# A change to a kernel

A Trainium2 kernel in raw Bass. Each change is traced through the code before it is run; then its result is given, and at the end why.

## The inputs

From the reference program:

~~~python
D_MODEL = 1024
BATCH = 1
SEQ = 128
DEPTH = 1
DEC_BATCH = 1
DEC_SEQ = 256
PAST_LEN = 128
GRID_W = 64
D_CONV = D_MODEL
D_RNN = D_MODEL
N_RNN_HEADS = 8
RNN_HEAD_DIM = D_RNN // N_RNN_HEADS
CONV_MIX_W = 3
CONV_MIX_LEFT = 1
RNN_CONV_W = 4
RNN_CONV_LEFT = 2
RG_C = 8.0
N_GROUPS = 4
EXPERTS_PER_GROUP = 8
N_EXPERTS = N_GROUPS * EXPERTS_PER_GROUP
TOP_K = 2
D_EXPERT = 512
EPS = 1e-6
D_IN = 3 * D_CONV + 2 * D_RNN + 2 * D_MODEL
IN_SPLITS = (D_CONV, 2 * D_CONV, 3 * D_CONV, 3 * D_CONV + D_RNN, 3 * D_CONV + 2 * D_RNN,
             3 * D_CONV + 2 * D_RNN + D_MODEL)
F32 = jnp.float32
kernel_name = 'hybrid_conv_rglru_hmoe_diffusion_step'
~~~

The reference program's inputs, by name, type and shape:

~~~text
x_prompt: float32 [1, 128, 1024]
x_sample: float32 [1, 256, 1024]
state_rnn: float32 [1, 1, 2, 1024]
c: float32 [1, 1024]
c_ctx: float32 [1024]
w_ada: float32 [1, 1024, 6144]
b_ada: float32 [1, 6144]
g_norm1: float32 [1, 1024]
g_norm2: float32 [1, 1024]
w_in: float32 [1, 1024, 7168]
conv_w: float32 [1, 3, 1024]
w_conv_out: float32 [1, 1024, 1024]
rnn_conv_w: float32 [1, 4, 1024]
rnn_conv_b: float32 [1, 1024]
w_gate_a: float32 [1, 2, 8, 128, 128]
b_gate_a: float32 [1, 2, 1024]
w_gate_x: float32 [1, 2, 8, 128, 128]
b_gate_x: float32 [1, 2, 1024]
lam: float32 [1, 2, 1024]
w_rnn_out: float32 [1, 1024, 1024]
w_o: float32 [1, 1024, 1024]
w_router_group: float32 [1, 1024, 4]
b_router_group: float32 [1, 4]
w_router_expert: float32 [1, 1024, 32]
b_router_expert: float32 [1, 32]
w1: float32 [1, 32, 1024, 512]
w3: float32 [1, 32, 1024, 512]
w2: float32 [1, 32, 512, 1024]
g_final: float32 [1024]
~~~

## The kernel

This version passes the check below. Parts that the changes do not touch are left out, as marked.

~~~python
from contextlib import ExitStack
import concourse.bass as bass
from concourse import mybir
F32 = mybir.dt.float32
F32R = mybir.dt.float32r
U32 = mybir.dt.uint32
I32 = mybir.dt.int32
ALU = mybir.AluOpType
ACT = mybir.ActivationFunctionType
AX_X = mybir.AxisListType.X
P = 128
EPS = 1e-6
RG_C = 8.0
GRID_W = 64
def layer_program(nc, x_prompt, x_sample, state_rnn, c, c_ctx, w_ada, b_ada, g_norm1, g_norm2, w_in,
# ... lines 16 to 18 left out
    D = w_o.shape[1]
    NP_TOK = x_prompt.shape[1]
    NS_TOK = x_sample.shape[1]
    T = NP_TOK + NS_TOK
    TT = T // P
    KD = D // P
    NG = w_router_group.shape[2]
    NE = w_router_expert.shape[2]
    EG = NE // NG
    FE = w1.shape[3]
    JF = FE // P
    assert NP_TOK == P and D == 1024 and FE == 512 and NS_TOK % GRID_W == 0
    CW = 512
# ... lines 32 to 38 stand in the diff
    GAP = 3
    S0 = NP_TOK + GAP
    TG = S0 + NS_TOK
    ROWS = NS_TOK // GRID_W
    CG = 1 + NP_TOK + 1 + ROWS * (GRID_W + 1)
    CAP = 80
    OB = 4
    OC = (T - CAP) // OB
    OT = OB * OC
    assert CAP + OT == T
    FEW = 40
    BADA, CCTX, CSMP, GN1, GN2, STF, STB = 0, 48, 56, 64, 72, 80, 88
    CVW, RCW, RCB, BGA, BGX, LAM, NPAR = 96, 120, 152, 160, 176, 192, 208
    NPA = 96
# ... lines 53 to 58 stand in the diff
    wro_v = w_rnn_out[0].rearrange("(k p) n -> p k n", p=P)
    wo_v = w_o[0].rearrange("(k p) n -> p k n", p=P)
# ... lines 61 to 64 left out
    stream, chunks = [], []
# ... lines 66 to 78 left out
    W_IN = [("xr", 0), 0, ("xr", 1), ("c", 0), 1, ("v", 0), ("b", 0), 2, ("g", 0), ("c", 1), 3, ("v", 1),
            ("b", 1), ("g", 1), ("ma", 0), ("ma", 1), ("mb", 0), ("mb", 1)]
    START = [("par", 0), ("par", 1), ("adaR", 0), ("xT", 0), ("xT", 1), ("xT", 2), ("xT", 3), ("adaR", 1),
             ("adaC", 0), ("xT", 4), ("xT", 5), ("xT", 6), ("xT", 7), ("adaR", 2), ("adaC", 1),
# ... lines 83 to 110 stand in the diff
        def sem(name):
            return ctx.enter_context(nc.semaphore(name))
        CHUNK = 4 * KD * CW
# ... lines 114 to 125 left out
        def over(name, region, shape, dt=F32, offset=0):
            return nc.alloc_sbuf_tensor_at(name, shape, dt, offset=base[region] + offset)
# ... lines 128 to 135 left out
        assert 4 * 2 * KD * T <= sizes["ra"] and 8 * KD * T <= sizes["gw"] + sizes["cp"]
        xcy = over("xcy", "xcy", [P, KD * TG])
        hg = over("hg", "hg", [P, KD * T])
# ... lines 139 to 145 stand in the diff
        ident = sb("ident", [P, P])
        ones = sb("ones", [P, P])
# ... lines 148 to 159 stand in the diff
        stc = sb("stc", [P, 16])
        stat = sb("stat", [P, 3, 3, TT])
        wr = sb("wr", [P, KD, NG + NE])
# ... lines 163 to 173 left out
        counts = sb("counts", [P, NE], I32)
        count_of = [sb(f"count_of{s}", [1, 1], I32) for s in range(2)]
        cmax = sb("cmax", [P, 1])
# ... lines 177 to 183 stand in the diff
        pick = oh[:, 0:n_oh].rearrange("p (t k e) -> p t k e", t=TT, k=2)
        tok_oh = oh[:, n_oh:2 * n_oh].rearrange("p (t k e) -> p t k e", t=TT, k=2)
        both = oh[:, 2 * n_oh:2 * n_oh + TT * NE].rearrange("p (t e) -> p t e", t=TT)
# ... lines 187 to 189 left out
        gw = gate_w[:, :].rearrange("p (x d h j) -> p x d h j", x=2, d=2, h=KD)
        G1, A2, B2 = mod_sb[:, 0], mod_sb[:, 1], mod_sb[:, 2]
# ... lines 192 to 201 left out
        SA = lru[:, 0:KD * T].rearrange("p (k t) -> p k t", k=KD)
# ... lines 203 to 205 left out
        G2 = cp[:, 0:2 * D].rearrange("p (c d) -> p c d", c=2)
        gfin = cp[:, 2 * D:3 * D]
        gtmp = xrp[:, :, 0:T]
        xrp_f = xrp[:, :, :].rearrange("p b t -> p (b t)")
# ... lines 210 to 216 stand in the diff
        h2 = xcy[:, 0:2 * D].rearrange("p (b d) -> p b d", b=2)
        h2T = xcy[:, 2 * D:3 * D].rearrange("p (k t) -> p k t", k=KD)
        row_junk = lru[:, 2 * D + 2 * FE + 2 * QUART:3 * D + 2 * FE + 2 * QUART]
# ... lines 220 to 233 left out
        yg = ring[:, 0:TT, :].rearrange("p b (k d) -> p b k d", k=KD * CW // D)
        o_rows = ring[:, 3, 0:TT * D].rearrange("p (b d) -> p b d", b=TT)
# ... lines 236 to 245 stand in the diff
        x_in = sem("x_in")
        x_again = sem("x_rows_again")
        gate_w_in = sem("gate_w_in")
# ... lines 249 to 254 stand in the diff
        mean_ready = sem("mean_ready")
# ... lines 256 to 260 left out
        ya_split = sem("ya_split")
# ... lines 262 to 271 left out
        conv_done = sem("conv_done")
# ... lines 273 to 280 stand in the diff
        h2_ready = sem("h2_ready")
# ... lines 282 to 295 left out
        moe_hi = sem("moe_hi_ready")
# ... lines 297 to 330 left out
        o_slots = sem("overflow_slots")
# ... lines 332 to 337 stand in the diff
        block = ctx.enter_context(nc.Block())
        def wait_tile(eng, name):
            eng.wait_ge(tile_done, N_OF[name] + 1)
        def wait_read(eng, name):
# ... lines 342 to 396 stand in the diff
            eng.tensor_tensor(pair[:, 1], src, pair[:, 0].bitcast(F32), ALU.subtract).then_inc(done, 1)
# ... lines 398 to 405 stand in the diff
            if kind == "ada":
                return ada_v[:, :, CW * half:CW * (half + 1)]
# ... lines 408 to 412 left out
        def slot_k(n):
            return ring[:, n % SLOTS, :].rearrange("p (k n) -> p k n", k=KD)
        moe_slots = [ring[:, 0, :], ring[:, 1, :], gate_w[:, :], ring[:, 2, :], ring[:, 3, :], slot5[:, :]]
        moe_landed = [landed[0], landed[1], landed[4], landed[2], landed[3], landed[5]]
        MSUBS = SUBS + 1
        assert MSUBS == 4 and 4 * NSPLIT % SUBS == 0
        def slot_of(c):
            return (c - 1) % MSLOTS
        def moe_count(i, c):
            before_moe = 0 if slot_of(c) in (2, 5) else N1 // SLOTS
# ... lines 423 to 429 left out
        def moe_write_lo(eng, i, c, js=range(4)):
            for j in js:
                sub = moe_sub(j)
                eng.wait_ge(moe_hi, quarters_before(i, c) + j + 1)
                eng.tensor_tensor(sub[:, 1, :], moe_slots[slot_of(c)][:, j * QUART:(j + 1) * QUART],
                                  sub[:, 0, :].bitcast(F32), ALU.subtract).then_inc(moe_lo, 1)
        @block.sync
        def _(eng):
            def rows_of(dst, src, sem_):
                eng.dma_start(dst, src).then_inc(sem_, 16)
# ... lines 440 to 451 left out
            for n, (kind, half) in enumerate(chunks):
# ... lines 453 to 457 left out
                if n == 8:
                    eng.wait_ge(consts, 2)
# ... lines 460 to 462 left out
                if n == 6:
                    for x, src in enumerate((w_gate_a, w_gate_x)):
                        for d in range(2):
                            eng.dma_start(gw[:, x, d, :, :], src[0, d].rearrange("h i j -> i h j"))\
                                .then_inc(gate_w_in, 16)
# ... lines 468 to 478 stand in the diff
                        wait_chunk_used(eng, N1 - SLOTS + (0, 1, None, 2, 3)[slot_of(c)])
# ... lines 480 to 528 left out
        def _(eng):
# ... lines 530 to 534 left out
            eng.affine_select(out=before[:, :], in_=ones[:, :], compare_op=ALU.is_gt, fill=0.0,
                              base=0, pattern=[[1, P]], channel_multiplier=-1).then_inc(consts, 1)
            eng.iota(iota[:, :], pattern=[[1, T]], base=0, channel_multiplier=0,
                     allow_small_or_imprecise_dtypes=True).then_inc(consts, 1)
            eng.iota(tok[:, :], pattern=[[P, TT]], base=0, channel_multiplier=1,
                     allow_small_or_imprecise_dtypes=True).then_inc(consts, 1)
            def gather(e, s, all_rows=False):
# ... lines 542 to 545 left out
                def rows(n):
# ... lines 547 to 553 left out
                with eng.If(count > FEW):
# ... lines 555 to 561 stand in the diff
            eng.wait_ge(flag_ready, 1)
# ... lines 563 to 604 left out
        def _(eng):
            def open_tile(name):
                n = N_OF[name]
                if n >= BANKS:
                    eng.wait_ge(bank_free[n % BANKS], n // BANKS)
                return bank[n % BANKS]
            def transpose_params(j):
                rows = (NPA, NPAR - NPA)[j]
                ps = open_tile(("par", j))
                eng.wait_ge(params_in[j], 16 * (7 if j == 0 else 6))
                eng.transpose(ps[:, 0:rows], par_rows[0:rows, j, :], ident[0:rows, 0:rows])\
                    .then_inc(tile_done, 1)
            def transpose_x(k):
                ps = open_tile(("xT", k))
                eng.wait_ge(xs_ready, TT)
                for t in range(TT):
                    mm = eng.transpose(ps[:, t * P:(t + 1) * P], xs[:, t, k * P:(k + 1) * P], ident[:, :])
# ... lines 622 to 654 stand in the diff
                    q = quarter_of(kind, CT * half + m)
                    _, pair = quarter(q)
                    wait_split(eng, q)
                    for k in range(KD):
# ... lines 659 to 662 left out
                        mm = eng.matmul(ps[:, 0:T], pair[:, 0, k, :], x[:, 0, k, :],
                                        start=False, stop=(k == KD - 1))
                    mm.then_inc(tile_done, 1)
            def gates(b):
                for h in (2 * b, 2 * b + 1):
                    eng.wait_ge(xc_ready, h + 1)
                    for d in range(2):
                        for x in range(2):
                            ps = open_tile(("gate", h, d, x))
                            eng.matmul(ps[:, 0:TG], gw[:, x, d, h, :], xc[:, h, :],
                                       start=True, stop=True).then_inc(tile_done, 1)
            eng.wait_ge(consts, 6)
# ... lines 675 to 677 left out
            for n, item in enumerate(W_IN):
                if isinstance(item, int):
                    if item == 0:
                        eng.wait_ge(gate_w_in, 64)
# ... lines 682 to 696 stand in the diff
            def out_rows(t, half):
                ps = open_tile(("wo", t, half))
                n = C_OF[("wo", half)]
                wait_chunk(eng, n)
                for k in range(KD):
                    if t == 0 and half == 0:
                        eng.wait_ge(merged_ready, k + 1)
                    mm = eng.matmul(ps[:, :], SA[:, k, t * P:(t + 1) * P], slot_k(n)[:, k, :],
                                    start=(k == 0), stop=(k == KD - 1))
                mm.then_inc(tile_done, 1)
            def transpose_h2(t, half):
                ps = open_tile(("h2T", t, half))
                eng.wait_ge(h2_ready, 2 * t + half + 1)
                for m in range(4):
                    k = 4 * half + m
                    mm = eng.transpose(ps[:, m * P:(m + 1) * P], h2[:, t % 2, k * P:(k + 1) * P], ident[:, :])
                mm.then_inc(tile_done, 1)
            def route(t):
# ... lines 715 to 718 left out
                for k in range(KD):
                    mm = eng.matmul(ps[:, 0:NG + NE], h2T[:, k, :], wr[:, k, :],
# ... lines 721 to 819 left out
            with eng.If(most > CAP):
# ... lines 821 to 831 left out
                with eng.Fori(0, NE) as e:
# ... lines 833 to 843 left out
                    for j in range(JF):
                        eng.wait_ge(o_z, e * JF + j + 1)
                        for m in range(2):
                            w = ring[:, m, :].rearrange("p (k n) -> p k n", k=KD)
                            for k in range(KD):
                                mm = eng.matmul(bank[2 + m][:, 0:OT], w[:, k, j * P:(j + 1) * P],
# ... lines 850 to 854 left out
                    for b in range(OB):
                        eng.wait_ge(o_y, e * (2 * OB) + 2 * b + 1)
                        for half in range(2):
                            for j in range(JF):
                                mm = eng.matmul(bank[4 + half][0:OC, :], oz[:, j, b * OC:(b + 1) * OC],
                                                w[:, j, half * 512:(half + 1) * 512],
                                                start=(j == 0), stop=(j == JF - 1))
                        mm.then_inc(o_down, 1)
        @block.scalar
        def _(eng):
# ... lines 865 to 869 left out
            def tile(name):
                n = N_OF[name]
                eng.wait_ge(tile_done, n + 1)
# ... lines 873 to 903 stand in the diff
                eng.dma_start(dst, src).then_inc(sem_, 16)
# ... lines 905 to 919 left out
            eng.wait_ge(mean_ready, 1)
# ... lines 921 to 937 stand in the diff
            eng.wait_ge(pads_zero, 2)
# ... lines 939 to 946 left out
            def gate_sigmoids(b):
                if b >= 1:
                    eng.wait_ge(batch_done, b)
                for h in (2 * b, 2 * b + 1):
                    for d in range(2):
                        for x, (dst, bias) in enumerate(((r_b, BGA), (i_b, BGX))):
                            ps, free = tile(("gate", h, d, x))
                            col = bias + d * KD + h
                            eng.activation(dst[:, d, h % 2, :], ps[:, 0:TG], ACT.Sigmoid,
                                           bias=pT[:, col:col + 1]).then_inc(free, 1)
# ... lines 957 to 977 left out
            def copy_c(half):
                for m in range(CT):
# ... lines 980 to 982 left out
                    eng.activation(cpad[:, m, 1:1 + NP_TOK], ps[:, 0:NP_TOK], ACT.Copy)
                    eng.activation(cpad[:, m, 2 + NP_TOK:].rearrange("p (r q) -> p r q", r=ROWS)[:, :, 0:GRID_W],
# ... lines 985 to 990 stand in the diff
                    ps, free = tile(("g", k))
                    if k >= 2:
                        eng.wait_ge(hg_ready, k - 1)
                    else:
# ... lines 995 to 1000 stand in the diff
            copy_xr(0)
# ... lines 1002 to 1015 left out
            gate_exps(1)
# ... lines 1017 to 1023 stand in the diff
            gate_roots(2)
            gelus(0)
            copy_c(1)
            gate_sigmoids(3)
            gate_exps(3)
# ... lines 1029 to 1035 stand in the diff
                for k in range(KD):
# ... lines 1037 to 1045 stand in the diff
            for k in range(KD):
                feed_behind("yb", k)
                if k == 2:
                    for kk in range(KD):
                        wait_read(eng, ("b", kk))
# ... lines 1051 to 1067 stand in the diff
            eng.dma_start(state_new[0, 0].rearrange("d (k p) -> (d k) p", p=P), st_sb)\
                .then_inc(state_out, 16)
            def route_copies(t):
                for half in range(2):
# ... lines 1072 to 1074 left out
                    eng.activation(h2T[:, 4 * half:4 * half + 4, :].rearrange("p k t -> p (k t)"),
                                   ps[:, :], ACT.Copy).then_inc(free, 1)
# ... lines 1077 to 1090 left out
            def hi(i, c, js=range(4)):
                for j in js:
                    q = quarters_before(i, c) + j
# ... lines 1094 to 1100 stand in the diff
                    eng.activation(moe_sub(j)[:, 0, :], moe_slots[slot_of(c)][:, j * QUART:(j + 1) * QUART],
                                   ACT.Copy).then_inc(moe_hi, 1)
            hi(0, 1)
# ... lines 1104 to 1117 left out
            def z_hi(e):
                eng.wait_ge(zT_done, e + 1)
                eng.activation(zT_hl[:, 0, 0:JF * CAP], bank[6][:, 0:JF * CAP], ACT.Copy).then_inc(zT_a, 1)
# ... lines 1121 to 1194 left out
        def _(eng):
# ... lines 1196 to 1200 left out
            def tile(name):
# ... lines 1202 to 1207 stand in the diff
                for j, (a, b) in enumerate(((0, NPA), (NPA, NPAR))):
                    ps, free = tile(("par", j))
                    eng.tensor_copy(pT[:, a:b], ps[:, 0:b - a]).then_inc(free, 1)
                    wait_read(eng, ("par", j))
            def mean_square(norm, sl):
                eng.tensor_scalar(stat[:, norm, 1, sl], stat[:, norm, 0, sl], 1.0 / D, EPS,
                                  ALU.mult, ALU.add).then_inc(mean_ready, 1)
# ... lines 1215 to 1218 left out
            for t in range(TT):
                eng.tensor_scalar(xs[:, t, :], x_in_rows[:, t, :], stat[:, 0, 0, t:t + 1], None, ALU.mult)\
# ... lines 1221 to 1258 stand in the diff
                last = eng.scalar_tensor_tensor(out=A1[:, :, cnd], in0=mod[:, KD:2 * KD, cnd], scalar=1.0,
                                                in1=pT[:, GN1:GN1 + KD], op0=ALU.add, op1=ALU.mult)
# ... lines 1261 to 1265 left out
            for k in range(KD + 1):
                if k < KD:
                    wait_read(eng, ("xT", k))
                    for cnd, (a, b) in enumerate(((0, NP_TOK), (NP_TOK, T))):
                        last = eng.tensor_scalar(xTr[:, k, a:b], xTr[:, k, a:b], A1[:, k, cnd:cnd + 1],
                                                 mod[:, k, cnd:cnd + 1], ALU.mult, ALU.add)
                    last.then_inc(h_whole, 1)
# ... lines 1273 to 1373 left out
            def times_gelu(half):
                for m in range(CT):
                    k = CT * half + m
                    n = N_OF[("g", k)]
                    eng.wait_ge(bank_free[n % BANKS], n // BANKS + 1)
# ... lines 1379 to 1391 left out
            gate_inputs(1)
# ... lines 1393 to 1409 stand in the diff
                eng.tensor_tensor(SB[:, k, :], ps[:, 0:T], SB[:, k, :], ALU.mult).then_inc(free, 1)
# ... lines 1411 to 1413 left out
            for k in range(KD):
                ps, free = tile(("ya", k))
                wait_read(eng, ("ma", k))
                eng.tensor_tensor(SA[:, k, :], ps[:, 0:T], SA[:, k, :], ALU.mult).then_inc(free, 1)
# ... lines 1418 to 1430 stand in the diff
                    cols = slice(half * CW, (half + 1) * CW)
                    ps, free = tile(("wo", t, half))
                    eng.tensor_tensor(wo_tmp, ps[:, :], G1[:, cnd, cols], ALU.mult).then_inc(free, 1)
                    eng.wait_ge(free, N_OF[("wo", t, half)] // BANKS + 1)
# ... lines 1435 to 1440 left out
            def norm2(t):
                cnd = 0 if t == 0 else 1
                eng.wait_ge(rms_ready, t + 2)
                then(eng.reciprocal(stat[:, 1, 0, t:t + 1], stat[:, 1, 2, t:t + 1]))
                if t >= 2:
                    eng.wait_ge(h2_out[t - 2], 16)
                    eng.wait_ge(tile_done, N_OF[("h2T", t - 2, 1)] + 1)
                halves = [slice(a, a + CW) for a in range(0, D, CW)]
                for cols in halves:
                    last = eng.scalar_tensor_tensor(out=h2[:, t % 2, cols], in0=x_rows[:, t, cols],
# ... lines 1451 to 1496 left out
            def place(t):
# ... lines 1498 to 1503 left out
                for k in range(2):
                    last = eng.tensor_scalar(rank_oh[:, t, k, :], iota[:, 0:CAP], rank[:, t, k:k + 1],
                                             None, ALU.is_equal)
                last.then_inc(onehots_ready, 1)
            def slots(t):
                eng.scalar_tensor_tensor(out=main_w[:, t, :], in0=rank[:, t, :], scalar=float(CAP),
                                         in1=wts[:, t, :], op0=ALU.is_lt, op1=ALU.mult)
                then(eng.tensor_scalar(slot_f[:, t, :], rank[:, t, :], float(CAP - 1), None, ALU.min))
# ... lines 1512 to 1520 stand in the diff
            norm2(0)
# ... lines 1522 to 1533 left out
            eng.reduce_max(cmax[:, :], ps[:, 0:NE], AX_X).then_inc(free, 1)
# ... lines 1535 to 1597 left out
            y_half(0, quarters_before(PAIRS, 0), (PAIRS - 1) * 16)
# ... lines 1599 to 1604 stand in the diff
                                              op0=ALU.mult, op1=ALU.add))
                then(eng.tensor_tensor(y0, y0, G2[:, 0 if t == 0 else 1, :], ALU.mult))
                eng.tensor_tensor(x_rows[:, t, :], x_rows[:, t, :], y0, ALU.add).then_inc(done, 1)
# ... lines 1608 to 1686 left out
def kernel(**inputs):
# ... lines 1688 to 1693 left out
    for name in _INS:
        a = _np.ascontiguousarray(inputs[name])
        arrays[f"in_{name}"] = a
        args.append(nc.dram_tensor(f"in_{name}", a.shape, _mybir.dt.from_np(a.dtype), kind="ExternalInput").ap())
    d = inputs["c"].shape[1]
    outs = [inputs["x_prompt"].shape, inputs["x_sample"].shape, (inputs["x_prompt"].shape[0], 1, 2, d)]
    for i, shape in enumerate(outs):
        args.append(nc.dram_tensor(f"out_{i}", shape, _mybir.dt.float32, kind="ExternalOutput").ap())
# ... lines 1702 to 1704 left out
~~~

## The check

Each version is built for the chip and then run in the instruction-level simulator with its race detector on. The run must end, and the outputs must be finite and agree with the reference within bounds. A version can fail by a data race, a semaphore race, a deadlock, NaN or inf, wrong values, a read of memory that it has not written, or a refusal by the build. The simulator fills memory that was never written with NaN and refuses most reads of bytes that still belong to an earlier tile.

## Change 1, to the kernel above

~~~diff
--- before.py
+++ after.py
@@ -32,7 +32,6 @@
     CT = CW // P
     SLOTS = 4
     MSLOTS = 6
-    ASUBS = 5
     SUBS = 3
     QUART = KD * CW // 4
     BANKS = 6
@@ -53,6 +52,7 @@
     h2_dram = nc.dram_tensor("h2_rows", [T, D], F32).ap()
     y_dram = nc.dram_tensor("expert_rows", [NE * CAP, D], F32).ap()
     oy_dram = nc.dram_tensor("overflow_rows", [NE * OT, D], F32).ap()
+    mod_dram = nc.dram_tensor("modulation_rows", [2 * 4 * KD, P], F32).ap()
     ada_v = w_ada[0].rearrange("(k p) n -> p k n", p=P)
     win_v = w_in[0].rearrange("(k p) n -> p k n", p=P)
     wco_v = w_conv_out[0].rearrange("(k p) n -> p k n", p=P)
@@ -83,28 +83,34 @@
              ("adaR", 3), ("adaC", 2), ("adaC", 3)]
     stream += START
     chunks += [("ada", j) for j in range(4)]
+    ADA_AFTER = {("v", 0): 4, ("b", 0): 5, ("g", 0): 6, ("c", 1): 7, ("v", 1): 8, ("b", 1): 9, ("g", 1): 10,
+                 ("ma", 0): 11}
     for item in W_IN:
         if isinstance(item, int):
             add_gates(item)
         else:
             add_chunk(*item)
+            if item in ADA_AFTER:
+                j = ADA_AFTER[item]
+                if j > 4:
+                    stream.append(("adaC", j - 1))
+                chunks.append(("ada", j))
+                stream.append(("adaR", j))
+    stream += [("adaC", 11), ("modT",)]
     for kind in ("yb", "ya"):
         add_chunk(kind, 0)
         add_chunk(kind, 1)
-    for j in range(4, 12):
-        chunks.append(("ada", j))
-        stream.append(("adaR", j))
-        if j > 4:
-            stream += [("adaB", j - 1, 0), ("adaB", j - 1, 1)]
-    stream += [("adaB", 11, 0), ("adaB", 11, 1), ("state",)]
+    stream += [("state",)]
     NSPLIT = len(chunks)
     chunks += [("wo", 0), ("wo", 1)]
     stream += WO_ON
     N_OF = {s: n for n, s in enumerate(stream)}
     C_OF = {s: n for n, s in enumerate(chunks)}
+    SPLIT = [n for n in range(NSPLIT) if chunks[n][0] != "ada"]
+    NQ = 4 * len(SPLIT)
     N1 = len(chunks)
     PAIRS = NE // 2
-    assert len(N_OF) == len(stream) and N1 % SLOTS == 0
+    assert len(N_OF) == len(stream) and N1 % SLOTS == 0 and NQ % SUBS == 0
     with ExitStack() as ctx:
         def sb(name, shape, dt=F32):
             return ctx.enter_context(nc.sbuf_tensor(name, shape, dt))
@@ -139,7 +145,6 @@
         lru = over("lru", "lru", [P, 4 * 4 * TG])
         xrp = over("xrp", "xrp", [P, 2, TG + 3])
         subs = over("subs", "sub", [P, SUBS, 2, QUART], F32R)
-        subs_more = over("subs_more", "gw", [P, ASUBS - SUBS, 2, QUART], F32R)
         sub3 = over("sub3", "lru", [P, 2, QUART], F32R, offset=4 * (2 * D + 2 * FE))
         oh = sb("oh", [P, 2 * TT * 2 * NE + TT * NE + TT * 2 * CAP])
         pT = sb("pT", [P, NPAR])
@@ -148,12 +153,10 @@
         before = sb("before", [P, P])
         iota = sb("iota", [P, T])
         tok = sb("tok", [P, TT])
-        cvec = sb("cvec", [P, KD, 2])
-        cst_all = sb("cst", [P, 4 * KD + P], F32R)
-        selc = sb("selc", [5, 2])
-        selv = sb("selv", [5, 2])
-        selb = sb("selb", [5, 2, P])
+        cvec = sb("cvec", [P, KD, 32])
+        selc = sb("selc", [P, 2])
         mod = sb("mod", [P, 2 * KD, 2])
+        mod2 = sb("mod2", [P, 2, 4, KD])
         A1 = sb("A1", [P, KD, 2])
         sp = sb("sp", [P, 6, 16])
         rate = sb("rate", [P, 2, 16])
@@ -177,7 +180,6 @@
         flag = sb("flag", [P, 1], I32)
         oidx = [sb(f"oidx{b}", [OC, 1], U32) for b in range(OB)]
         bank = [ctx.enter_context(nc.psum_tensor(f"bank{i}", [P, 512], F32)) for i in range(BANKS + 1)]
-        cst = cst_all[:, 0:4 * KD].rearrange("p (k n) -> p k n", k=KD)
         x_in_rows = xcy[:, 0:TT * D].rearrange("p (t d) -> p t d", t=TT)
         oh_u = oh[:, :].bitcast(U32)
         n_oh = TT * 2 * NE
@@ -210,7 +212,9 @@
         wo_tmp = xrp_f[:, 0:CW]
         par_rows = xrp_f[:, 0:2 * P].rearrange("p (j n) -> p j n", j=2)
         ABUF = 4
-        arow = xcy[0:5, 0:ABUF * CW].rearrange("p (s n) -> p s n", s=ABUF)
+        arow = xcy[:, 0:ABUF * CW].rearrange("p (s n) -> p s n", s=ABUF)
+        arow_late = oh[:, 0:CW]
+        mod_rows = xrp_f[0:2 * 4 * KD, CW:CW + P]
         st_sb = xrp_f[0:16, CW + P:CW + 2 * P]
         le = xrp_f[:, CW:CW + TT * NE].rearrange("p (t e) -> p t e", t=TT)
         rank_m = xrp_f[:, 0:2 * NE].rearrange("p (k e) -> p k e", k=2)
@@ -236,10 +240,8 @@
         o_junk = ring[:, 3, TT * D:(TT + 1) * D]
         landed = [sem(f"chunk_landed{s}") for s in range(MSLOTS)]
         hi_ready = sem("hi_ready")
-        lo_v = sem("lo_by_vector")
         lo_p = sem("lo_by_gpsimd")
         act_hi = sem("activation_hi")
-        ada_quarter = sem("ada_quarter_used")
         tile_done = sem("tile_done")
         bank_free = [sem(f"bank_free{s}") for s in range(BANKS)]
         params_in = [sem("params_a_in"), sem("params_b_in")]
@@ -249,6 +251,7 @@
         router_in = sem("router_in")
         consts = sem("consts")
         cvec_ready = sem("cvec_ready")
+        cvec_zero = sem("cvec_zero")
         lam_exp = sem("lam_exp")
         rate_ready = sem("rate_ready")
         ssq_ready = sem("ssq_ready")
@@ -273,8 +276,9 @@
         hg_ready = sem("hg_ready")
         merged_ready = sem("merged_ready")
         selectors = sem("selectors")
-        arow_bias_in = [sem(f"ada_bias_in{s}") for s in range(ABUF)]
-        gn2_in = sem("g_norm2_in")
+        gain_ready = sem("norm2_gain_ready")
+        mod_out = sem("modulation_out")
+        mod_in = [sem(f"modulation_in{v}") for v in range(4)]
         gfin_in = sem("g_final_in")
         state_out = sem("state_out")
         x1_ready = sem("x1_ready")
@@ -332,6 +336,7 @@
         o_yg_in = [sem(f"overflow_yg_in{t}") for t in range(TT)]
         o_added = sem("overflow_added")
         y_rows = y_dram.rearrange("(e r) d -> e r d", e=NE)
+        mod_rows_v = mod_dram.rearrange("(c v k) p -> c v (k p)", c=2, v=4)
         oy_rows = oy_dram.rearrange("(e r) d -> e r d", e=NE)
         oslot_f, oslot_u, over_w = slot_f, oh_u[:, 0:TT * 2].rearrange("p (t k) -> p t k", t=TT), \
             oh[:, TT * 2:TT * 4].rearrange("p (t k) -> p t k", t=TT)
@@ -342,55 +347,19 @@
             n = N_OF[name]
             eng.wait_ge(bank_free[n % BANKS], n // BANKS + 1)
         def quarter_of(kind, tile_):
-            return 4 * C_OF[(kind, tile_ // CT)] + tile_ % CT
+            return 4 * SPLIT.index(C_OF[(kind, tile_ // CT)]) + tile_ % CT
         def quarter(q):
-            n, m = q // CT, q % CT
-            pair = subs[:, sub_of(q)] if sub_of(q) < SUBS else subs_more[:, sub_of(q) - SUBS]
-            if chunks[n][0] == "ada":
-                return slot_k(n)[:, 2 * m:2 * m + 2, :], pair.rearrange("p x (k n) -> p x k n", k=2)
-            return slot_k(n)[:, :, m * P:(m + 1) * P], pair.rearrange("p x (k n) -> p x k n", k=KD)
-        def sub_of(q):
-            first = quarter_of("ada", 4 * CT)
-            r = (q - first) % ASUBS
-            return q % SUBS if q < first else ((first + r) % SUBS if r < SUBS else r)
+            n, m = SPLIT[q // CT], q % CT
+            return slot_k(n)[:, :, m * P:(m + 1) * P], \
+                subs[:, q % SUBS].rearrange("p x (k n) -> p x k n", k=KD)
         def wait_sub_free(eng, q):
-            users = [u for u in range(q) if sub_of(u) == sub_of(q)]
-            if users:
-                wait_quarter_used(eng, users[-1])
-            elif sub_of(q) >= SUBS:
-                wait_tile(eng, ("yb", KD - 1))
+            if q >= SUBS:
+                wait_quarter_used(eng, q - SUBS)
         def wait_quarter_used(eng, q):
-            kind, half = chunks[q // CT]
-            if kind != "ada":
-                wait_tile(eng, (kind, CT * half + q % CT))
-            elif q % CT == CT - 1:
-                wait_tile(eng, ("adaR", half))
-            else:
-                eng.wait_ge(ada_quarter, (CT - 1) * half + q % CT + 1)
-        def ada_rows_of(eng, j, share):
-            v, cols = j // 2 - 2, slice(j % 2 * CW, (j % 2 + 1) * CW)
-            dst = (G1, B2, A2, G2)[v]
-            scaled = v == 2
-            for cnd in range(2):
-                if share == (1 if scaled else cnd):
-                    ps, free = bank[N_OF[("adaB", j, cnd)] % BANKS], bank_free[N_OF[("adaB", j, cnd)] % BANKS]
-                    wait_tile(eng, ("adaB", j, cnd))
-                    out = dst[:, cnd, cols]
-                    if scaled:
-                        eng.wait_ge(gn2_in, 32)
-                        eng.scalar_tensor_tensor(out=out, in0=ps[:, :], scalar=1.0, in1=out,
-                                                 op0=ALU.add, op1=ALU.mult).then_inc(free, 1)
-                    elif share == 0:
-                        eng.activation(out, ps[:, :], ACT.Copy).then_inc(free, 1)
-                    else:
-                        eng.tensor_copy(out, ps[:, :]).then_inc(free, 1)
-        VQ = [q for q in range(4 * NSPLIT) if chunks[q // CT][0] == "ada"]
-        PQ = [q for q in range(4 * NSPLIT) if chunks[q // CT][0] != "ada"]
+            kind, half = chunks[SPLIT[q // CT]]
+            wait_tile(eng, (kind, CT * half + q % CT))
         def wait_split(eng, q):
-            if q in VQ:
-                eng.wait_ge(lo_v, VQ.index(q) + 1)
-            else:
-                eng.wait_ge(lo_p, PQ.index(q) + 1)
+            eng.wait_ge(lo_p, q + 1)
         def write_lo(eng, q, done):
             src, pair = quarter(q)
             eng.wait_ge(hi_ready, q + 1)
@@ -398,8 +367,10 @@
         def wait_chunk(eng, n):
             eng.wait_ge(landed[n % SLOTS], 16 * (n // SLOTS + 1))
         def wait_chunk_used(eng, n):
-            if n < NSPLIT:
-                wait_split(eng, 4 * n + 3)
+            if chunks[n][0] == "ada":
+                wait_tile(eng, ("adaR", chunks[n][1]))
+            elif n < NSPLIT:
+                wait_split(eng, 4 * SPLIT.index(n) + 3)
             else:
                 wait_tile(eng, ("wo", TT - 1, chunks[n][1]))
         def chunk_src(kind, half):
@@ -468,11 +439,16 @@
                 if n >= SLOTS:
                     wait_chunk_used(eng, n - SLOTS)
                 eng.dma_start(slot_k(n), chunk_src(kind, half)).then_inc(landed[n % SLOTS], 16)
+            wait_tile(eng, ("ya", KD - 1))
+            eng.wait_ge(mod_out, 16)
+            for v in (0, 2, 1, 3):
+                dst = (G1, B2, A2, G2)[v]
+                eng.dma_start(dst, mod_rows_v[:, v, :].partition_broadcast(P)).then_inc(mod_in[v], 16)
             def load(i, c, src, e):
                 slot = moe_slots[slot_of(c)]
                 if isinstance(i, int) and quarters_before(i, c) < 4 * MSLOTS:
                     if slot_of(c) == 2:
-                        wait_tile(eng, ("adaR", 11))
+                        wait_tile(eng, ("yb", KD - 1))
                     elif slot_of(c) == 5:
                         eng.wait_ge(h2_ready, 2 * TT)
                     else:
@@ -555,7 +531,7 @@
                     rows(CAP)
                 with eng.If(count <= FEW):
                     rows(FEW)
-            for q in PQ:
+            for q in range(NQ):
                 write_lo(eng, q, lo_p)
             moe_write_lo(eng, 0, 1)
             wait_read(eng, ("list",))
@@ -622,33 +598,29 @@
                 mm.then_inc(tile_done, 1)
             def ada_rows(j):
                 ps = open_tile(("adaR", j))
-                eng.wait_ge(cvec_ready, 3)
-                for m in range(CT):
-                    q = 4 * C_OF[("ada", j)] + m
-                    _, pair = quarter(q)
-                    wait_split(eng, q)
-                    for kk in range(2):
-                        k = 2 * m + kk
-                        c4 = cst_all[:, 4 * k:4 * k + P]
-                        eng.matmul(ps[:, :], c4, pair[:, 1, kk, :], start=(k == 0), stop=False)
-                        mm = eng.matmul(ps[:, :], c4, pair[:, 0, kk, :], start=False, stop=(k == KD - 1))
-                    mm.then_inc(tile_done if m == CT - 1 else ada_quarter, 1)
+                n = C_OF[("ada", j)]
+                eng.wait_ge(cvec_ready, 1)
+                wait_chunk(eng, n)
+                for k in range(KD):
+                    g = 32 * (k % 4)
+                    mm = eng.matmul(ps[g:g + 32, :], cvec[:, k, :], slot_k(n)[:, k, :], start=(k < 4), stop=(k >= 4))
+                mm.then_inc(tile_done, 1)
             def ada_columns(j):
                 ps = open_tile(("adaC", j))
-                eng.wait_ge(selectors, 4)
+                rows = arow[:, j, :] if j < 4 else arow_late
+                eng.wait_ge(selectors, 1)
                 wait_read(eng, ("adaR", j))
                 for m in range(CT):
-                    mm = eng.matmul(ps[:, 2 * m:2 * m + 2], arow[0:4, j % ABUF, m * P:(m + 1) * P],
-                                    selc[0:4, :], start=True, stop=True)
+                    mm = eng.matmul(ps[:, 2 * m:2 * m + 2], rows[:, m * P:(m + 1) * P], selc[:, :],
+                                    start=True, stop=True)
                 mm.then_inc(tile_done, 1)
-            def ada_spread(j):
-                for cnd in range(2):
-                    ps = open_tile(("adaB", j, cnd))
-                    if cnd == 0:
-                        wait_read(eng, ("adaR", j))
-                        eng.wait_ge(arow_bias_in[j % ABUF], 16 * (j // ABUF))
-                    eng.matmul(ps[:, :], selb[:, cnd, :], arow[:, j % ABUF, :], start=True, stop=True)\
-                        .then_inc(tile_done, 1)
+            def transpose_mod():
+                ps = open_tile(("modT",))
+                for j in range(4, 12):
+                    wait_read(eng, ("adaC", j))
+                eng.wait_ge(gain_ready, 2)
+                eng.transpose(ps[0:2 * 4 * KD, 0:P], mod2[:, :, :, :].rearrange("p c v k -> p (c v k)"), ident[:, :])\
+                    .then_inc(tile_done, 1)
             def project(kind, half, x, ready=None):
                 for m in range(CT):
                     ps = open_tile((kind, CT * half + m))
@@ -682,15 +654,17 @@
                     gates(item)
                 else:
                     project(item[0], item[1], h_hl, h_ready if n == 0 else None)
+                    if item in ADA_AFTER:
+                        j = ADA_AFTER[item]
+                        if j > 4:
+                            ada_columns(j - 1)
+                        ada_rows(j)
+            ada_columns(11)
+            transpose_mod()
             project("yb", 0, hs_hl, hs_split)
             project("yb", 1, hs_hl)
             project("ya", 0, h_hl, ya_split)
             project("ya", 1, h_hl)
-            for j in range(4, 12):
-                ada_rows(j)
-                if j > 4:
-                    ada_spread(j - 1)
-            ada_spread(11)
             ps = open_tile(("state",))
             eng.wait_ge(batch_done, 4)
             eng.transpose(ps[0:16, 0:P], stc[:, :], ident[:, :]).then_inc(tile_done, 1)
@@ -873,31 +847,24 @@
                 return bank[n % BANKS], bank_free[n % BANKS]
             fed = [0]
             def feed(last_q):
-                while fed[0] <= min(last_q, 4 * NSPLIT - 1):
+                while fed[0] <= min(last_q, NQ - 1):
                     q = fed[0]
                     src, pair = quarter(q)
                     if q % 4 == 0:
-                        wait_chunk(eng, q // 4)
+                        wait_chunk(eng, SPLIT[q // 4])
                     wait_sub_free(eng, q)
                     eng.activation(pair[:, 0], src, ACT.Copy).then_inc(hi_ready, 1)
                     fed[0] += 1
-            def bias_row(j):
-                if j >= 2 * ABUF:
-                    wait_tile(eng, ("adaB", j - ABUF, 1))
-                eng.dma_start(arow[4:5, j % ABUF, :], b_ada[0:1, j * CW:(j + 1) * CW])\
-                    .then_inc(arow_bias_in[j % ABUF], 16)
-            def ada_copies(j):
-                for m in range(CT):
-                    feed(4 * C_OF[("ada", j)] + m + (SUBS if j < 4 else ASUBS))
-                    if m == 0 and 6 <= j + 2 < 12:
-                        bias_row(j + 2)
+            def ada_copy(j):
                 ps, free = tile(("adaR", j))
                 if j < 4:
                     eng.wait_ge(xs_ready, TT)
-                elif j >= 2 * ABUF:
-                    wait_tile(eng, ("adaB", j - ABUF, 1))
-                eng.activation(arow[0:4, j % ABUF, :], ps[0:4, :], ACT.Copy)\
-                    .then_inc(free, 1)
+                    dst = arow[:, j, :]
+                else:
+                    dst = arow_late
+                    if j > 4:
+                        wait_tile(eng, ("adaC", j - 1))
+                eng.activation(dst, ps[:, :], ACT.Copy).then_inc(free, 1)
             def feed_behind(kind, k):
                 feed(quarter_of(kind, k) + SUBS)
             def rows_of(dst, src, sem_):
@@ -921,17 +888,16 @@
             eng.activation(stat[:, 0, 2, :], stat[:, 0, 1, :], ACT.Sqrt).then_inc(rms_ready, 1)
             wait_read(eng, ("par", 0))
             wait_read(eng, ("par", 1))
-            eng.activation(cvec[:, :, :], pT[:, CCTX:CCTX + 2 * KD].rearrange("p (c k) -> p k c", c=2),
+            eng.wait_ge(cvec_zero, 1)
+            eng.activation(cvec[:, :, 0:2], pT[:, CCTX:CCTX + 2 * KD].rearrange("p (c k) -> p k c", c=2),
                            ACT.Silu).then_inc(cvec_ready, 1)
-            eng.wait_ge(cvec_ready, 1)
-            eng.activation(cst[:, :, 0:2], cvec[:, :, :], ACT.Copy).then_inc(cvec_ready, 1)
-            feed(SUBS - 1)
             for name, number in START[2:]:
                 if name == "xT":
                     ps, free = tile(("xT", number))
                     eng.activation(xTr[:, number, :], ps[:, 0:T], ACT.Copy).then_inc(free, 1)
                 elif name == "adaR":
-                    ada_copies(number)
+                    ada_copy(number)
+            feed(SUBS - 1)
             for k in range(KD):
                 eng.wait_ge(h_whole, k + 1)
                 eng.activation(h_hl[:, 0, k, :], xTr[:, k, :], ACT.Copy).then_inc(act_hi, 1)
@@ -985,6 +951,8 @@
                                    ps[:, NP_TOK:T].rearrange("p (r q) -> p r q", r=ROWS), ACT.Copy)\
                         .then_inc(free, 1)
                     feed_behind("c", CT * half + m)
+                if half:
+                    ada_copy(7)
             def gelus(half):
                 for m in range(CT):
                     k = CT * half + m
@@ -995,6 +963,7 @@
                         eng.wait_ge(xc_ready, KD)
                     eng.activation(gtmp[:, k % 2, :], ps[:, 0:T], ACT.Gelu_apprx_tanh).then_inc(free, 1)
                     feed_behind("g", k)
+                ada_copy(6 if half == 0 else 10)
             def follow(kind, half):
                 for m in range(CT):
                     feed_behind(kind, CT * half + m)
@@ -1017,7 +986,9 @@
             feed_behind("v", 0)
             gate_roots(1)
             follow("v", 0)
+            ada_copy(4)
             follow("b", 0)
+            ada_copy(5)
             gate_sigmoids(2)
             gate_exps(2)
             feed_behind("g", 0)
@@ -1029,7 +1000,9 @@
             feed_behind("v", 4)
             gate_roots(3)
             follow("v", 1)
+            ada_copy(8)
             follow("b", 1)
+            ada_copy(9)
             gelus(1)
             eng.wait_ge(batch_done, 4)
             for kind, dst in (("ma", SA), ("mb", SB)):
@@ -1037,9 +1010,15 @@
                     ps, free = tile((kind, k))
                     eng.activation(dst[:, k, :], ps[:, 0:T], ACT.Sigmoid).then_inc(free, 1)
                     feed_behind(kind, k)
+                    if kind == "ma" and k == CT - 1:
+                        ada_copy(11)
                     if kind == "mb":
                         eng.wait_ge(hg_ready, KD)
                         eng.activation(hs_hl[:, 0, k, :], hs[:, k, :], ACT.Copy).then_inc(act_hi, 1)
+            ps, free = tile(("modT",))
+            eng.activation(mod_rows, ps[0:2 * 4 * KD, 0:P], ACT.Copy).then_inc(free, 1)
+            wait_read(eng, ("modT",))
+            eng.dma_start(mod_dram[:, :], mod_rows).then_inc(mod_out, 16)
             eng.wait_ge(hs_split, KD)
             rows_of(x_rows[:, 0, :], x_prompt[0], x_again)
             rows_of(x_rows[:, 1:TT, :], x_sample[0].rearrange("(t p) d -> p t d", p=P), x_again)
@@ -1051,17 +1030,8 @@
                         eng.activation(h_hl[:, 0, kk, :], ya_in[:, kk, :], ACT.Copy).then_inc(act_hi, 1)
             follow("ya", 0)
             follow("ya", 1)
-            for cnd in range(2):
-                eng.dma_start(A2[:, cnd, :], g_norm2[0].partition_broadcast(P)).then_inc(gn2_in, 16)
+            wait_tile(eng, ("yb", KD - 1))
             eng.dma_start(gfin, g_final.partition_broadcast(P)).then_inc(gfin_in, 16)
-            eng.wait_ge(ya_split, KD)
-            bias_row(4)
-            bias_row(5)
-            for j in range(4, 12):
-                ada_copies(j)
-                if j > 4:
-                    ada_rows_of(eng, j - 1, 0)
-            ada_rows_of(eng, 11, 0)
             ps, free = tile(("state",))
             eng.activation(st_sb, ps[0:16, 0:P], ACT.Copy).then_inc(free, 1)
             wait_read(eng, ("state",))
@@ -1094,7 +1064,7 @@
                     if j == 0:
                         eng.wait_ge(moe_landed[slot_of(c)], moe_count(i, c))
                     if isinstance(i, int) and q < SUBS:
-                        last = max(u for u in range(4 * NSPLIT) if sub_of(u) == q)
+                        last = max(u for u in range(NQ) if u % SUBS == q)
                         wait_quarter_used(eng, last)
                     elif not isinstance(i, int) or q > SUBS:
                         eng.wait_ge(moe_used, q - MSUBS + 1)
@@ -1202,6 +1172,7 @@
                 n = N_OF[name]
                 eng.wait_ge(tile_done, n + 1)
                 return bank[n % BANKS], bank_free[n % BANKS]
+            eng.memset(cvec[:, :, :], 0.0).then_inc(cvec_zero, 1)
             eng.memset(cpad, 0.0).then_inc(pads_zero, 1)
             eng.memset(lg[:, :, :], -3.0e38)
             def copy_params():
@@ -1221,38 +1192,30 @@
                     .then_inc(xs_ready, 1)
                 if t == 1:
                     copy_params()
-            eng.wait_ge(cvec_ready, 2)
-            eng.wait_ge(consts, 2)
-            eng.tensor_scalar(cst_all[:, 4 * KD:], ones[:, :], 0.0, None, ALU.mult)
-            eng.tensor_tensor(cst[:, :, 2:4], cvec[:, :, :], cst[:, :, 0:2].bitcast(F32), ALU.subtract)\
-                .then_inc(cvec_ready, 1)
             eng.memset(xrp[:, :, :], 0.0).then_inc(pads_zero, 1)
             eng.wait_ge(consts, 6)
-            eng.tensor_tensor(selc[:, :], ident[0:5, 0:2], ident[0:5, 2:4], ALU.add).then_inc(selectors, 1)
-            eng.wait_ge(selectors, 1)
-            eng.tensor_scalar(selv[:, :], selc[:, :], ident[0:5, 4:5], None, ALU.add).then_inc(selectors, 1)
-            eng.wait_ge(selectors, 2)
-            for cnd in range(2):
-                eng.tensor_scalar(selb[:, cnd, :], ones[0:5, :], selv[:, cnd:cnd + 1], None, ALU.mult)\
-                    .then_inc(selectors, 1)
-            def ada_lo(j, ms):
-                for m in ms:
-                    write_lo(eng, 4 * C_OF[("ada", j)] + m, lo_v)
+            eng.reduce_sum(selc[:, :], ident[:, :].rearrange("p (g r) -> p r g", g=4)[:, 0:2, :], AX_X)\
+                .then_inc(selectors, 1)
             def ada_columns(j):
                 ps, free = tile(("adaC", j))
                 bias = pT[:, BADA + CT * j:BADA + CT * (j + 1)]
                 for cnd in range(2):
+                    if j < 4:
+                        dst = mod[:, CT * j:CT * (j + 1), cnd]
+                    else:
+                        dst = mod2[:, cnd, j // 2 - 2, CT * (j % 2):CT * (j % 2 + 1)]
                     last = eng.tensor_tensor(
-                        mod[:, CT * j:CT * (j + 1), cnd],
-                        ps[:, 0:2 * CT].rearrange("p (m c) -> p m c", c=2)[:, :, cnd], bias, ALU.add)
+                        dst, ps[:, 0:2 * CT].rearrange("p (m c) -> p m c", c=2)[:, :, cnd], bias, ALU.add)
                 last.then_inc(free, 1)
+            def norm2_gain():
+                for j in (8, 9):
+                    wait_read(eng, ("adaC", j))
+                for cnd in range(2):
+                    eng.scalar_tensor_tensor(out=mod2[:, cnd, 2, :], in0=mod2[:, cnd, 2, :], scalar=1.0,
+                                             in1=pT[:, GN2:GN2 + KD], op0=ALU.add, op1=ALU.mult)\
+                        .then_inc(gain_ready, 1)
             for j in range(4):
-                ada_lo(j, range(0, 2))
-                if j >= 2:
-                    ada_columns(j - 2)
-                ada_lo(j, range(2, CT))
-            ada_columns(2)
-            ada_columns(3)
+                ada_columns(j)
             for j in range(4):
                 wait_read(eng, ("adaC", j))
             for cnd in range(2):
@@ -1393,17 +1356,26 @@
             scans(1)
             conv_grid(0)
             times_b(0)
+            ada_columns(4)
             gate_inputs(2)
             scans(2)
+            ada_columns(5)
             times_gelu(0)
+            ada_columns(6)
             gate_inputs(3)
             scans(3)
             conv_grid(1)
+            ada_columns(7)
             times_b(1)
+            ada_columns(8)
+            ada_columns(9)
+            norm2_gain()
             times_gelu(1)
+            ada_columns(10)
             for k in range(KD):
                 eng.wait_ge(hg_ready, k + 1)
                 split_lo(hs_hl, hs, k, KD + k + 1, hs_split)
+            ada_columns(11)
             for k in range(KD):
                 ps, free = tile(("yb", k))
                 wait_read(eng, ("mb", k))
@@ -1418,13 +1390,6 @@
                 wait_read(eng, ("ya", k))
                 wait_read(eng, ("yb", k))
                 eng.tensor_tensor(SA[:, k, :], SA[:, k, :], SB[:, k, :], ALU.add).then_inc(merged_ready, 1)
-            for j in range(4, 12):
-                ada_lo(j, range(0, 2))
-                if j >= 6:
-                    ada_rows_of(eng, j - 2, 1)
-                ada_lo(j, range(2, CT))
-            ada_rows_of(eng, 10, 1)
-            ada_rows_of(eng, 11, 1)
             def residual(t):
                 cnd = 0 if t == 0 else 1
                 for half in range(2):
@@ -1512,9 +1477,8 @@
                 then(eng.scalar_tensor_tensor(out=slot_f[:, t, :], in0=rt[:, t, 46:48], scalar=float(CAP),
                                               in1=slot_f[:, t, :], op0=ALU.mult, op1=ALU.add))
                 eng.tensor_copy(slot_u[:, t, :], slot_f[:, t, :]).then_inc(slots_ready, 1)
-            for j in range(4, 12):
-                for cnd in range(2):
-                    wait_read(eng, ("adaB", j, cnd))
+            for v in range(3):
+                eng.wait_ge(mod_in[v], 16)
             eng.wait_ge(x_again, 32)
             eng.wait_ge(consts, 6)
             residual(0)
@@ -1599,6 +1563,7 @@
             moe_write_lo(eng, PAIRS, 0, range(SUBS, 4))
             y_half(1, quarters_before(PAIRS, 0) + 4, (PAIRS - 1) * 16)
             eng.wait_ge(gfin_in, 16)
+            eng.wait_ge(mod_in[3], 16)
             def add_experts(t, w, done, then):
                 y0, y1 = yg[:, t, 0, :], yg[:, t, 1, :]
                 then(eng.scalar_tensor_tensor(out=y0, in0=y1, scalar=w[:, t, 1:2], in1=y0,
~~~

### Trace

1. The hunks in order.
- Constants: `ASUBS` goes, DRAM `mod_dram` [64, 128] arrives.
- Stream and chunks: the eight late `ada` chunks move between the `W_IN` items. `adaB` goes, `adaC` 4..11 and `modT` arrive, with `SPLIT` and `NQ`.
- Buffers: `subs_more`, `cst_all`, `selv` and `selb` go. `cvec` becomes [P, 8, 32], `selc` [P, 2], and `mod2` is new. `arow` covers 128 partitions, `arow_late` lies in `oh`, `mod_rows` in `xrp`.
- Semaphores: `lo_v`, `ada_quarter`, `arow_bias_in` and `gn2_in` go. `cvec_zero`, `gain_ready`, `mod_out` and `mod_in` arrive.
- Helpers: quarters count only split chunks, and `ada_rows_of` goes.
- Sync: four broadcast loads of G1, A2, B2, G2. The gate_w expert load now waits for `("yb", 7)`.
- GpSimd writes all low parts.
- TensorE: fp32 `ada_rows` into four quadrants, then `transpose_mod`.
- ScalarE: `ada_copy`, the `mod_rows` store, and the late ada loop removed.
- VectorE: `ada_columns` 4..11 and `norm2_gain` are interleaved. The late `ada_lo` loop is removed and `mod_in` is waited for.

2. Counts. The chunks are 4 + 14 + 8 + 4 + 2 = 32, so `N1 % SLOTS` is 0. `SPLIT` has 18 entries, so `NQ` = 72 and 72 % 3 = 0. Chunk 8 is ada 4, 9 is b0, 12 is ada 6, 22 is ada 11, 28 and 29 are ya, 30 and 31 are wo. TensorE issues project, `ada_columns(j - 1)`, `ada_rows(j)`, in the stream's order. The numbering agrees.

3. Is the quadrant sum valid? k = 0..3 write partitions 0, 32, 64, 96 with `start=(k < 4)`, and k = 4..7 accumulate. The Trainium skill's PSUM page says a first matmul clears bits only in its bank and the quadrants it writes, so the four groups stay apart. Columns 2..31 of `cvec` are zero from the memset, and ScalarE waits for `cvec_zero` before Silu. All 128 rows of `ps` are written. `selc` sums ident columns 32g + r for r = 0, 1, so it selects partitions with p % 32 = r, which adds the four partial sums. The values are right.

4. Layout of the modulation. Chunk j writes `mod2[:, cnd, j // 2 - 2, 4 * (j % 2) ...]`, for v = 0..3 and k = 0..7. The transpose gives [64, 128], and the DRAM view `c v (k p)` restores feature 128k + p. `norm2_gain` waits for the reads of `adaC` 8 and 9 and computes (1 + scale) times `pT[72:80]`. `transpose_mod` waits for `gain_ready` 2 and all eight reads. Every byte is written before its read.

5. Can the new interleaving deadlock? Three places are tightest.
- b0: `adaC 4` needs the bank of v3, freed before `ada_columns(4)` if `conv_grid(0)` or `times_b(0)` reads v; those lines are left out. `adaR 5` needs the bank of `adaR 4`, freed by `ada_copy(4)`.
- g0: VectorE waits for `adaC 5` before `times_gelu(0)`. `feed_behind("g", 0)` has already fed g3 before `gelus(0)`, so TensorE reaches `adaC 5`.
- g1: VectorE waits for `adaC 9` before `times_gelu(1)`. `follow("b", 1)` feeds up to g6, and gelu k = 4 feeds g7. k = 4 and 5 need `hg_ready` 3 and 4, which half 0 gives. Only k = 6 needs a product of half 1. No cycle appears.

6. Chunk slots. Chunk 12 waits for `adaR 4`, chunk 22 for `adaR 9`, chunk 26 for `adaR 11`. Each of those tiles lies earlier in the TensorE order than the first use of the waiting chunk. This closes.

7. Reused memory. `arow` follows `xs_ready` at TT, as before. `arow_late` needs 512 of `oh`'s 960 floats; `ada_copy(j)` waits for `adaC j - 1` and TensorE waits for the read of `adaR j`, which orders both directions. `mod_rows` is xrp floats 512..639, overlapping gtmp buffer 1; the mb loop's `wait_ge(hg_ready, KD)` precedes it. Its DMA read ends before `mod_in`, which VectorE awaits before `residual(0)`.

8. Waits lost with the removed loop. The old ScalarE queue ran `ada_copies(4..11)`; its feeds waited for TensorE quarters that needed `lo_v`, written by VectorE after its `SA + SB` loop. ScalarE was thereby ordered behind every VectorE read of SB. Does anything replace that before the expert copies?

9. After `follow("ya", 1)` ScalarE now waits for `("yb", 7)`, starts the `gfin` DMA, copies `("state",)`, and comes to `hi(0, 1)`. For j = 0..2 it waits for the tiles of quarters 69, 70, 71 (ya5..ya7). For j = 3, q = 3: the test `q < SUBS` fails and `q > SUBS` fails, so there is no wait. The write goes to `moe_sub(3)`, by `MSUBS = SUBS + 1` the buffer `sub3`.

10. Addresses. `sub3` begins at lru float 2 * 1024 + 2 * 512 = 3072 and holds 2 * 1024 floats; its high half is 3072..4095. SA is lru 0..3071. SB's definition is left out, but in a 6192-float lru it naturally follows at 3072, placing SB[:, 0..2] under the high half and k up to 5 under both halves.

11. Does a tile wait cover VectorE's `SA[:, k, :] + SB[:, k, :]`? Tile ya7 needs the bank of ya1, and the state tile the bank of ya2. VectorE frees ya2 at its multiplication, before adding SB[:, 2]. So finished ya7 and state tiles prove the additions for k = 0 and 1 only. SB[:, 2], floats 3840..4223, can still be unread when ScalarE writes 3840..4095.

12. Does `moe_landed[0]` cover it? Its load follows sync's waits for ya7, `mod_out` (ScalarE) and `wait_chunk_used(28)`, which is `lo_p` (GpSimd). None depends on the additions. The DMA is long, so actual time usually separates them, but no semaphore does. GpSimd's low write of the fourth quarter, covering SB up to k = 5, waits only on `moe_hi` and inherits the gap. Lines 1077 to 1090 are left out; from what is printed, only definitions surround that place.

13. Forecast. The arithmetic, numbering and queue order hold. The fault met first is the lost order between VectorE's last SB reads and the writes of `sub3`, a data race for the detector on any schedule. The remaining doubts are the unseen SB line and a possible hidden wait before `hi(0, 1)`.

Verdict before the run: it fails with a data race (chance of passing: 30 in 100).

### Result

The version failed with a data race.

~~~text
RaceCondition: Single-core race (core 0)
WRITE(sub3_62) without proper synchronization with prior op READ(lru_59) which is DVE instruction #271, but this WRITE is only synchronized with DVE instructions through #270.
Prior Instruction I-6026 : DVE TensorTensor wait:S[bank_free5]>=21 out=[dt.float32@lru_59_set+768:[[6192, 128], [1, 384]]] in=[dt.float32@lru_59_set+768:[[6192, 128], [1, 384]], dt.float32@lru_59_set+3840:[[6192, 128], [1, 384]]] op=AluOpType.add  update:S[merged_ready]++1
Current Instruction I-4934 : ACT Activation out=[dt.float32r@sub3_62_set:[[2048, 128], [1, 1024]]] in=[dt.float32@ring_49_set+3072:[[16384, 128], [1, 1024]], 0, 1, 0] func=ActivationFunctionType.Copy  update:S[moe_hi_ready]++1
~~~

## Trying a fix

Steps 8 to 12 found this fault. `sub3_62` is the fourth-quarter buffer written by `hi(0, 1)` at lru 3072..4095. DVE instruction #271 is the k = 2 addition, reading lru 3840..4223; ScalarE is ordered only through #270. It needs all KD `merged_ready` increments first; GpSimd then inherits that order through `moe_hi`.

~~~diff
--- before.py
+++ after.py
@@ -1071,4 +1071,5 @@
                     eng.activation(moe_sub(j)[:, 0, :], moe_slots[slot_of(c)][:, j * QUART:(j + 1) * QUART],
                                    ACT.Copy).then_inc(moe_hi, 1)
+            eng.wait_ge(merged_ready, KD)
             hi(0, 1)
             norm_rows(0)
~~~

Each addition raises `merged_ready` once, so count KD covers every remaining SB read before `sub3` is written, and the low half follows by `moe_hi`. ScalarE has fed all 72 quarters by then, so VectorE can finish its additions without it and no cycle appears. The remaining risk is another lost order in the left-out buffer definitions, or a numerical fault that the race hid. Chance of passing: 80 in 100.

The patched version passed the check.

The pass bears out the cause, and the patch cures it; the patched version was not run on a chip. The placement adds some order: the j = 0..2 writes also wait, though they do not touch SB, and `sub3` reaches only SB[:, 0..5], so the last two additions are not needed: a count of 6 covers its readers, not all KD as the text before the patch says. The change is kept whole. `4 * NSPLIT % SUBS == 0` still checks the old count; it is harmless, since `NQ % SUBS == 0` is asserted too.

## Why change 1 failed

The rule comes from the code: a write to overlaid memory must be ordered after its earlier readers have finished reading, here directly or through a chain of waits. Before the change, ScalarE's late feeds waited for TensorE tiles that needed `lo_v`, which VectorE raised after its additions.

The Trainium skill's overview calls unsynchronised access by independent engines a real hazard, so a chip could merge overwritten SB values; not run.

The trace in hindsight. The forecast was right. Steps 8, 9 and 11 decided it.

Step 5 is false in "Only k = 6 needs a product of half 1": `hg_ready` 5 is needed at k = 6 and 6 at k = 7. Step 1 is false in "GpSimd writes all low parts": VectorE keeps `split_lo(hs_hl, ...)` and a `moe_write_lo`. Step 12 is too broad in "None depends on the additions": the ya7 tile needs the bank of ya1, which VectorE frees after the k = 0 addition. None depends on the additions from k = 2 on, so the conclusion stands.

Step 10 guessed SB's start, and the message confirms it: 3840 - 2 * 384 = 3072. Step 12 left unseen lines open; the message shows that they hold no sufficient wait. Step 5 also rested on left-out uses of v; the patched version's run shows no deadlock there. Step 12's remark on usual timing was not tested.

To carry over. When a stage between two users of overlaid memory is moved away, find which waits inside it ordered the later write behind the earlier reads. A bank release counts only up to the instruction that increments it, not the one after.
